# A change to a kernel

A Trainium2 kernel in raw Bass. Each change is traced through the code before it is run; then its result is given, and at the end why.

## The inputs

From the reference program:

~~~python
D_MODEL = 1024
BATCH = 1
SEQ = 256
DEPTH = 2
BLOCK = 128
MLA_HEADS = 8
MLA_NOPE = 64
MLA_ROPE = 32
MLA_V = 64
MLA_Q_RANK = 256
MLA_KV_RANK = 128
ROPE_BASE = 10000.0
CONV_CH = 256
CONV_GROUPS = 4
CONV_WIDTH = 31
SWA_HEADS = 4
SWA_KV_HEADS = 2
SWA_HEAD_DIM = 64
WINDOW = 128
MLA_OUT = MLA_HEADS * MLA_V
SWA_OUT = SWA_HEADS * SWA_HEAD_DIM
D_MIX = MLA_OUT + CONV_CH + SWA_OUT
IN_SPLITS = (MLA_Q_RANK, MLA_KV_RANK, MLA_ROPE, 2 * CONV_CH,
             SWA_HEADS * SWA_HEAD_DIM, SWA_KV_HEADS * SWA_HEAD_DIM, SWA_KV_HEADS * SWA_HEAD_DIM)
D_IN = 256 + 128 + 32 + 512 + 256 + 128 + 128
N_SUBKEYS = 128
N_EXPERTS = N_SUBKEYS * N_SUBKEYS
PEER_HEADS = 8
PEER_QDIM = 256
PEER_TOPK = 16
DN_ALPHA = (2 * DEPTH) ** 0.25
DN_BETA = (8 * DEPTH) ** -0.25
EPS = 1e-6
ADA_SCALE = 0.1
kernel_name = "hybrid_mla_conformer_swa_peer_deepnorm"
_drawn_inputs = setup_inputs
def setup_inputs(seed: int = 0) -> dict:
    key = jax.random.key(seed)
    ks = jax.random.split(key, 32)
    f32 = jnp.float32
    L, D = DEPTH, D_MODEL
    def nrm(k, shape, scale):
        return jax.random.normal(k, shape, f32) * scale
    def gain(k, shape):
        return 1.0 + 0.02 * jax.random.normal(k, shape, f32)
    return {
        "x": nrm(ks[0], (BATCH, SEQ, D), 1.0),
        "c": nrm(ks[1], (BATCH, D), 1.0),
        "w_ada": nrm(ks[2], (L, D, 6 * D), ADA_SCALE * D ** -0.5),
        "b_ada": nrm(ks[3], (L, 6 * D), 0.02),
        "w_in": nrm(ks[4], (L, D, D_IN), D ** -0.5),
        "g_q": gain(ks[5], (L, MLA_Q_RANK)),
        "w_uq": nrm(ks[6], (L, MLA_Q_RANK, MLA_HEADS * (MLA_NOPE + MLA_ROPE)), MLA_Q_RANK ** -0.5),
        "g_kv": gain(ks[7], (L, MLA_KV_RANK)),
        "w_ukv": nrm(ks[8], (L, MLA_KV_RANK, MLA_HEADS * (MLA_NOPE + MLA_V)), MLA_KV_RANK ** -0.5),
        "w_dw": nrm(ks[9], (L, CONV_WIDTH, CONV_CH), CONV_WIDTH ** -0.5),
        "b_dw": nrm(ks[10], (L, CONV_CH), 0.02),
        "g_conv": gain(ks[11], (L, CONV_CH)),
        "b_conv": nrm(ks[12], (L, CONV_CH), 0.02),
        "w_pw": nrm(ks[13], (L, CONV_CH, CONV_CH), CONV_CH ** -0.5),
        "b_pw": nrm(ks[14], (L, CONV_CH), 0.02),
        "sinks": nrm(ks[15], (L, SWA_HEADS), 1.0),
        "w_o": nrm(ks[16], (L, D_MIX, D), DN_BETA * D_MIX ** -0.5),
        "g_ln1": gain(ks[17], (L, D)),
        "b_ln1": nrm(ks[18], (L, D), 0.02),
        "w_pq": nrm(ks[19], (L, D, PEER_HEADS * PEER_QDIM), D ** -0.5),
        "sub_keys": nrm(ks[20], (L, PEER_HEADS, 2, N_SUBKEYS, PEER_QDIM // 2), (PEER_QDIM // 2) ** -0.5),
        "u_tab": nrm(ks[21], (L, N_EXPERTS, D), D ** -0.5),
        "v_tab": nrm(ks[22], (L, N_EXPERTS, D), DN_BETA),
        "g_ln2": gain(ks[23], (L, D)),
        "b_ln2": nrm(ks[24], (L, D), 0.02),
    }
def setup_inputs(seed=0):
    import zlib
    import numpy as np
    out = dict(_drawn_inputs(seed))
    spreads = {}
    factors = {'g_q': 4.278, 'g_kv': 3.329, 'g_conv': 2.699, 'b_conv': 3.123, 'sinks': 5.752}
    for name, (base, spread) in spreads.items():
        noise = np.random.default_rng([zlib.crc32(name.encode()), seed]).standard_normal(out[name].shape)
        drawn = base * np.exp(spread * noise) if base else spread * noise
        out[name] = __import__('jax').numpy.asarray(drawn.astype(out[name].dtype))
    for name, factor in factors.items():
        out[name] = (out[name] * factor).astype(out[name].dtype)
    return out
~~~

## The kernel

This version passes the check below. Parts that the changes do not touch are left out, as marked.

~~~python
import concourse.bass as bass
from concourse import mybir
from concourse.alu_op_type import AluOpType as ALU
from contextlib import ExitStack
F32 = mybir.dt.float32
U32 = mybir.dt.uint32
ACT = mybir.ActivationFunctionType
AX = mybir.AxisListType
P = 128
LAYERS = 2
D = 1024
SEQ = 256
TB = SEQ // P
KC = D // P
Q_RANK, KV_RANK, ROPE, CONV, TAPS = 256, 128, 32, 256, 31
MH, NOPE, MV = 8, 64, 64
QK = NOPE + ROPE
SH, SKV, SD = 4, 2, 64
AH = MH + SH
O_CQ, O_CKV, O_KR, O_CONV = 0, 256, 384, 416
O_QS, O_KS, O_VS = 928, 1184, 1312
D_IN = 1440
PROJ_N = D_IN // 3
CC = CONV // P
PAD = TAPS - 1
PH, PK, TOPK, NSUB = 8, 128, 16, 128
NEXP = NSUB * NSUB
GROUPS = PH * TB
ADA_N = 6 * D // GROUPS
ALPHA = float((2 * LAYERS) ** 0.25)
EPS = 1e-6
MLA_SCALE = float(QK) ** -0.5
SWA_SCALE = float(SD) ** -0.5
LOWEST = -3.0e38
MASKED = -1.0e30
SH1, SC1, GT1, SH2, SC2, GT2 = range(6)
RECTS = [(0, 1, 16), (1, 1, 8), (2, 2, 5), (4, 4, 3), (8, 8, 1)]
NCAND = sum(na * nb for _, na, nb in RECTS)
C_ID = 0
C_FULL = C_ID + P
C_BAND = C_FULL + 2 * P
C_COS = C_BAND + 2 * P
C_SIN = C_COS + TB * ROPE // 2
C_IOTA = C_SIN + TB * ROPE // 2
C_ONES = C_IOTA + NCAND
C_HALF = C_ONES + P
C_END = C_HALF + 2
UR = 4
VR = 4
SPAN = 4
PICKS = GROUPS * TOPK
U_TURN = PICKS + UR
V_TURN = PICKS + VR
DVE_STEPS = 35
PICK_PARTS = 8
SMALL_LOADS = 10
ADA_C = ADA_N // P
ADA_FIRST = 6
COLS_B = 6 * KC
GT1_ROW, SC2_ROW, SH2_ROW, GT2_ROW = range(4)
TICK = [None]
def hold(eng, sem, value):
    eng.wait_ge(sem, value)
    if not isinstance(value, int):
        eng.sem_inc(TICK[0], 1)
class Chain:
    def __init__(self, eng, sem):
        self.eng, self.sem, self.base, self.n = eng, sem, 0, 0
    def __call__(self, ins):
        ins.then_inc(self.sem, 1)
        self.n += 1
    def sync(self):
        hold(self.eng, self.sem, self.base + self.n)
def retrieval_loop(eng, body, chain=None, steps=0):
    spans = GROUPS // SPAN
    start = chain.base + chain.n if chain else 0
    with eng.Fori(0, spans - 1) as it:
        for j in range(SPAN):
            if chain:
                chain.base, chain.n = it * (SPAN * steps) + (start + j * steps), 0
            body(it, it * SPAN + j, j, False)
            if chain:
                assert chain.n == steps, chain.n
    if chain:
        chain.base, chain.n = start + (spans - 1) * SPAN * steps, 0
    for j in range(SPAN):
        body(spans - 1, (spans - 1) * SPAN + j, j, True)
def build(nc, x, c, w_ada, b_ada, w_in, g_q, w_uq, g_kv, w_ukv, w_dw, b_dw, g_conv, b_conv, w_pw,
          b_pw, sinks, w_o, g_ln1, b_ln1, w_pq, sub_keys, u_tab, v_tab, g_ln2, b_ln2, consts, out):
    ctx = ExitStack()
    with ctx:
        def sb(name, shape, dt=F32):
            return ctx.enter_context(nc.sbuf_tensor(name, shape, dt))
        cst = sb("cst", [P, C_END])
        win = sb("win", [P, KC * D_IN])
        ring = sb("ring", [P, UR + VR, D])
# ... lines 97 to 99 left out
        modc = sb("modc", [P, LAYERS, COLS_B])
# ... lines 101 to 107 left out
        ccol = sb("ccol", [P, KC])
# ... lines 109 to 129 left out
        eidf = sb("eidf", [P, TOPK])
        best = sb("best", [P, TB, TOPK])
        nbest = sb("nbest", [P, TB])
        warm = sb("warm", [P, TB])
        uidx = sb("uidx", [P, TB, TOPK], U32)
        vidx = sb("vidx", [P, TB, TOPK], U32)
        gexp = sb("gexp", [P, TB, TOPK])
        gsum = sb("gsum", [P, TB])
        ginv = sb("ginv", [P, TB])
        dots = sb("dots", [P, TB, TOPK])
        gel = sb("gel", [P, TB, TOPK])
        coef = sb("coef", [P, TB, TOPK])
        diag = sb("diag", [P, VR, P])
        ident = cst[:, C_ID:C_ID + P]
        full_mask = cst[:, C_FULL:C_FULL + 2 * P]
        band_mask = cst[:, C_BAND:C_BAND + 2 * P]
# ... lines 146 to 148 left out
        zero_row = cst[0:1, C_FULL:C_FULL + P]
        any_row = cst[0:1, 0:512]
        iota_row = cst[:, C_IOTA:C_IOTA + NCAND]
        def view(t, lo, *shape):
            n = 1
            for d in shape:
                n *= d
            ap = t[:, lo:lo + n]
            if len(shape) == 2:
                return ap.rearrange("p (a b) -> p a b", a=shape[0])
            if len(shape) == 3:
                return ap.rearrange("p (a b c) -> p a b c", a=shape[0], b=shape[1])
            return ap
        def rows(ap, parts, shape):
            return ap[0:parts].rearrange("p (a b) -> p a b", a=shape)
        def over(ap, n):
            return ap.unsqueeze(1).to_broadcast([P, n, ap.shape[1]])
        def each(ap, n):
            return ap.unsqueeze(2).to_broadcast([P, ap.shape[1], n])
        win_w = view(win, 0, KC, D_IN)
        wo_w = view(wo, 0, KC, D)
        lnr = lnr3[:, 0:2, :]
        ada_w = [view(wo, t * KC * ADA_N, KC, ADA_N) for t in range(2)]
# ... lines 172 to 187 left out
        S = view(win, 5632, AH, 2 * P)
# ... lines 189 to 197 left out
        eq = view(junk, 0, TOPK // 2, NCAND)
        pb = [ctx.enter_context(nc.psum_tensor(f"pb{i}", [P, 512], F32)) for i in range(8)]
        Y = [(pb[0], pb[1]), (pb[2], pb[3])]
        Q_BANK, QS_BANK, ADA_BANK = pb[4], pb[5], (pb[6], pb[7])
        def mcol(l, part, k):
            return modc[:, l, part * KC + k:part * KC + k + 1]
        sum_batches = [(range(ADA_FIRST), pb[6]), (range(6, 12), pb[2]), (range(12, 13), pb[7]), (range(13, 16), pb[0])]
        sums_behind_projection = {1: (6,), 2: (7,), 3: (8,), 4: (9,), 5: (10, 11)}
        sums_behind_qkv, sums_behind_scores = (12,), (13, 14, 15)
        POOL_CHUNKS, POOL_BATCH = 6, 4
        IN_SPAN = POOL_CHUNKS + 1
        def in_span(j):
            left, groups = GROUPS - IN_SPAN, SPAN - 1
            return range(IN_SPAN + left * j // groups, IN_SPAN + left * (j + 1) // groups) if j < groups else range(0)
        def ada_tile(i):
            lo = KC * ADA_N
            return (view(win, 0, KC, ADA_N), view(win, lo, KC, ADA_N), view(win, 2 * lo, KC, ADA_N),
                    view(rr, 0, KC, ADA_N), view(rr, lo, KC, ADA_N))[i] if i < 5 else ada_w[i % 2]
        def pool_tile(i):
            tiles = (view(lnr3[:, :, :].rearrange("p a n -> p (a n)"), 0, KC, ADA_N), ada_w[0], ada_w[1])
            return tiles[(0, 0, 0, 1, 2, 0)[i]]
        def pool_place(i):
            if i < POOL_BATCH:
                return mods[:, :, :].rearrange("p a n -> p (a n)")[:, i * ADA_N:(i + 1) * ADA_N]
            return view(rr, 6976 + (i - POOL_BATCH) * ADA_N, ADA_N)
        def terms_place(i):
            if i == 14:
                return view(rr, 6976 + 2 * ADA_N, ADA_N)
            return h[:, i % 2, (i // 2 % 2) * 512:(i // 2 % 2) * 512 + ADA_N]
# ... lines 227 to 230 left out
        conv_col_made conv_act conv_pw_made conv_pw_out sc_made mask_out max_ready exp_out pT_made
        pT_out o_made o_out oT_made oT_out mix_made ln1_done h2_ready h2T_made h2T_out sk_made sk_out
        gained var_ready root_out q_made q_out qT_made qT_out s_made s_out wpq_in0 wpq_in1 idx_ready picks_ready
        gate_out u_used gelu_out coef_ready vidx_ready diag_ready v_used y_made ln2_done
        out_stored""".split()
        s = {n: ctx.enter_context(nc.semaphore(n)) for n in names}
        TICK[0] = s["tick"]
        first_in = [ctx.enter_context(nc.semaphore(f"first_in{i}")) for i in range(ADA_FIRST)]
        u_in = [ctx.enter_context(nc.semaphore(f"u_in{i}")) for i in range(UR)]
        v_in = [ctx.enter_context(nc.semaphore(f"v_in{i}")) for i in range(VR)]
# ... lines 241 to 244 left out
        def _(sp):
            sp.dma_start(cst[:, :], consts).then_inc(s["consts_in"], 16)
            sp.dma_start(ccol[:, :], c.rearrange("b (k p) -> p (b k)", p=P), allow_slow_non_contiguous=True).then_inc(s["c_in"], 16)
            def load_small(l):
                got = s["small_in"]
                sp.dma_start(wuq, w_uq[l].rearrange("(k p) n -> p k n", p=P)).then_inc(got, 16)
                sp.dma_start(wukv, w_ukv[l]).then_inc(got, 16)
                sp.dma_start(wpw, w_pw[l].rearrange("(k p) n -> p k n", p=P)).then_inc(got, 16)
                sp.dma_start(cols[:, 0:2], g_q[l].rearrange("(k p) -> p k", p=P), allow_slow_non_contiguous=True).then_inc(got, 16)
                sp.dma_start(cols[:, 2:3], g_kv[l].rearrange("(k p) -> p k", p=P), allow_slow_non_contiguous=True).then_inc(got, 16)
                for j, w in enumerate((b_dw, g_conv, b_conv, b_pw)):
                    sp.dma_start(cols[:, 3 + 2 * j:5 + 2 * j], w[l].rearrange("(k p) -> p k", p=P),
                                 allow_slow_non_contiguous=True).then_inc(got, 16)
                sp.dma_start(sinkb[:, :], sinks[l:l + 1, :].to_broadcast([P, SH])).then_inc(got, 16)
            def wpq_load(l, hd):
                src = w_pq[l].rearrange("(k p) n -> p k n", p=P)[:, :, hd * 2 * PK:(hd + 1) * 2 * PK]
                sp.dma_start(wpq_w[hd % 2], src).then_inc(s[f"wpq_in{hd % 2}"], 16)
            def ln_load(l, gain, offset):
                for j, w in enumerate((gain, offset)):
                    sp.dma_start(lnr[:, j, :], w[l:l + 1, :].to_broadcast([P, D])).then_inc(s["ln_in"], 16)
# ... lines 265 to 269 left out
            def chunk_load(i):
                got = first_in[i] if i < ADA_FIRST else s[f"ada_in{i % 2}"]
                sp.dma_start(ada_tile(i), w_ada[0].rearrange("(k p) n -> p k n", p=P)[:, :, i * ADA_N:(i + 1) * ADA_N]
                             ).then_inc(got, 16)
            def next_load(i, to, got):
                sp.dma_start(to, w_ada[1].rearrange("(k p) n -> p k n", p=P)[:, :, i * ADA_N:(i + 1) * ADA_N]
                             ).then_inc(got, 16)
            def pool_load(i):
                next_load(i, pool_tile(i), s[f"pool_in{i % 3}"])
# ... lines 279 to 352 left out
        def _(pool):
            asked = gained = 0
            def reciprocal_roots(lo, n, times):
                nonlocal asked
                for _ in range(times):
                    asked += 1
                    pool.wait_ge(s["var_ready"], asked)
                    nc.gpsimd.tensor_tensor(stat[:, lo:lo + n], stat[:, lo:lo + n],
                                            cst[:, C_HALF:C_HALF + n], ALU.pow).then_inc(s["root_out"], 1)
# ... lines 362 to 375 left out
            def gain_and_offset(t, done):
                nonlocal gained
                nc.gpsimd.tensor_tensor(xs[:, t, :], xs[:, t, :], lnr[:, 0, :], ALU.mult).then_inc(s["gained"], 1)
                gained += 1
                pool.wait_ge(s["gained"], gained)
                nc.gpsimd.tensor_tensor(xs[:, t, :], xs[:, t, :], lnr[:, 1, :], ALU.add).then_inc(done, 1)
            for l in range(LAYERS):
# ... lines 383 to 397 left out
                def gather_u(i, t, k):
                    hold(pool, s["u_used"], i * TOPK + (U_TURN * l + k + 1))
                    nc.gpsimd.indirect_dma_start(
                        out=ring[:, k % UR, :], out_offset=None, in_=u_flat,
                        in_offset=bass.IndirectOffsetOnAxis(ap=uidx[:, t, k:k + 1], axis=0)
                    ).then_inc(u_in[k % UR], 16)
                def gather_v(i, t, k):
                    hold(pool, s["v_used"], i * TOPK + (V_TURN * l + k + 1))
                    nc.gpsimd.indirect_dma_start(
                        out=ring[:, UR + k % VR, :], out_offset=None, in_=v_flat,
                        in_offset=bass.IndirectOffsetOnAxis(ap=vidx[:, t, k:k + 1], axis=0)
                    ).then_inc(v_in[k % VR], 16)
                def body(it, i, j, last):
                    more = not (last and j == SPAN - 1)
                    if more:
                        hold(pool, s["idx_ready"], i + (GROUPS * l + 2))
                    hold(pool, s["vidx_ready"], i + (GROUPS * l + 1))
                    for k in range(TOPK):
                        if more:
                            gather_u(i + 1, (j + 1) % TB, k)
                        gather_v(i, j % TB, k)
                pool.wait_ge(s["idx_ready"], GROUPS * l + 1)
                for k in range(TOPK):
                    gather_u(0, 0, k)
# ... lines 422 to 429 left out
        def _(act):
            copy = nc.scalar.copy
            f = nc.scalar.activation
            def sums_out(n):
                chunks, bank = sum_batches[n]
                act.wait_ge(s["ada_made"], chunks[-1] + 1)
                lo, m = chunks[0] * ADA_C, len(chunks) * ADA_C
                copy(modc[:, 0, lo:lo + m], bank[:, 0:m]).then_inc(s["ada_out"], len(chunks))
            def pool_sums_out(n, bank):
                lo, hi = ((0, POOL_BATCH), (POOL_BATCH, POOL_CHUNKS))[n]
                act.wait_ge(s["pool_made"], n + 1)
                copy(modc[:, 1, lo * ADA_C:hi * ADA_C], bank[:, 0:(hi - lo) * ADA_C]).then_inc(s["pool_out"], 1)
            def late_out(i):
                act.wait_ge(s["late_made"], i - POOL_CHUNKS + 1)
                copy(modc[:, 1, i * ADA_C:(i + 1) * ADA_C], ADA_BANK[i % 2][:, 0:ADA_C]).then_inc(s["late_out"], 1)
            def rows_out(l, part, banks):
                act.wait_ge(s["rep_made"], 4 * l + part + 1)
                for n in range(2):
                    e = copy(mods[:, part, n * 512:(n + 1) * 512], banks[n][:, :])
                e.then_inc(s["rep_out"], 1)
            act.wait_ge(s["c_in"], 16)
            f(ccol[:, :], ccol[:, :], ACT.Silu).then_inc(s["cs_ready"], 1)
            act.wait_ge(s["cols_made"], 1)
            nb, nl = LAYERS * COLS_B, 4 * LAYERS * KC
            copy(colT[:, 0:nb], pb[0][:, 0:nb])
            copy(colT[:, nb:nb + nl], pb[1][:, 0:nl]).then_inc(s["cols_out"], 1)
            sums_out(0)
            for l in range(LAYERS):
# ... lines 458 to 554 left out
                for b in range(4):
                    act.wait_ge(s["sk_made"], 4 * l + b + 1)
                    copy(skT[:, 4 * b:4 * b + 4, :], rows(pb[4 + b], P, 4)).then_inc(s["sk_out"], 1)
                def query_out(g):
                    hold(act, s["q_made"], g + (GROUPS * l + 1))
                    copy(qrow[:, :], Q_BANK[:, 0:2 * PK]).then_inc(s["q_out"], 1)
                    hold(act, s["qT_made"], g + (GROUPS * l + 1))
                    copy(qT2[:, :, :], rows(QS_BANK[:, 0:2 * P], P, 2)).then_inc(s["qT_out"], 1)
                def scores_out(g, t):
                    hold(act, s["s_made"], g + (GROUPS * l + 1))
                    copy(sc[:, t, :, :], rows(QS_BANK[:, 2 * P:4 * P], P, 2)).then_inc(s["s_out"], 1)
                def gate_exp(g, t):
                    hold(act, s["picks_ready"], g + (GROUPS * l + 1))
                    f(gexp[:, t, :], best[:, t, :], ACT.Exp, bias=nbest[:, t:t + 1],
                      accum_out=gsum[:, t:t + 1]).then_inc(s["gate_out"], 1)
                    f(warm[:, t:t + 1], cst[:, C_HALF:C_HALF + 1], ACT.Gelu)
                def gelu(g, t):
                    hold(act, s["u_used"], g * TOPK + (U_TURN * l + UR + TOPK))
                    f(gel[:, t, :], dots[:, t, :], ACT.Gelu).then_inc(s["gelu_out"], 1)
                def diagonals(i, t, ks):
                    for k in ks:
                        hold(act, s["v_used"], i * TOPK + (V_TURN * l + k + 1))
                        f(diag[:, k % VR, :], ident, ACT.Copy, scale=coef[:, t, k:k + 1]
                          ).then_inc(s["diag_ready"], 1)
                def body(it, i, j, last):
                    t = j % TB
                    hold(act, s["coef_ready"], i + (GROUPS * l + 1))
                    asks = not (last and j + 3 >= SPAN)
                    diagonals(i, t, range(12))
                    if asks:
                        query_out(i + 3)
                    diagonals(i, t, (12,))
                    if asks:
                        hold(act, s["idx_ready"], i + (GROUPS * l + 2))
                        scores_out(i + 3, (j + 3) % TB)
                    diagonals(i, t, (13,))
                    if not (last and j + 2 >= SPAN):
                        gate_exp(i + 2, t)
                    diagonals(i, t, (14, 15))
                    if last and l == 0:
                        for n in in_span(j):
                            late_out(n)
                    if not (last and j + 1 >= SPAN):
                        gelu(i + 1, (j + 1) % TB)
                for g in range(3):
# ... lines 600 to 609 left out
                    if g == 2:
                        act.wait_ge(s["idx_ready"], GROUPS * l + 1)
                    scores_out(g, t)
                rows_out(l, GT2_ROW, ADA_BANK)
                gate_exp(0, 0)
                gate_exp(1, 1)
                gelu(0, 0)
# ... lines 617 to 621 left out
        def _(dve):
# ... lines 623 to 641 left out
            def gain_and_offset(to, t, gain, offset, done):
                chain(v.tensor_tensor(to[:, t, :], xs[:, t, :], gain, ALU.mult))
                chain.sync()
                v.tensor_tensor(to[:, t, :], to[:, t, :], offset, ALU.add).then_inc(done, 1)
            def add_offsets(l, lo, hi):
                chain(v.tensor_tensor(modc[:, l, lo:hi], modc[:, l, lo:hi],
                                      colT[:, l * COLS_B + lo:l * COLS_B + hi], ALU.add))
                chain.sync()
            def ln_cols(which, l):
                lo = LAYERS * COLS_B + (which * LAYERS + l) * KC
                return colT[:, lo:lo + KC]
            def fold(l, scale, shift, gain, offset):
                scale = modc[:, l, scale * KC:(scale + 1) * KC]
                shift = modc[:, l, shift * KC:(shift + 1) * KC]
                chain(v.scalar_tensor_tensor(lift[:, :], scale, 1.0, offset, ALU.add, ALU.mult))
                chain.sync()
                chain(v.tensor_tensor(shift, shift, lift[:, :], ALU.add))
                chain(v.scalar_tensor_tensor(scale, scale, 1.0, gain, ALU.add, ALU.mult))
                chain.sync()
            def norm_stats(src, n):
                parts = max(1, n // 512)
                for q in range(parts):
                    chain(v.bn_stats(stat[:, 6 * q:6 * q + 6], src[:, q * (n // parts):(q + 1) * (n // parts)]))
                chain.sync()
                chain(v.bn_aggr(stat[:, 12:14], stat[:, 0:6 * parts]))
                chain.sync()
                v.tensor_scalar(stat[:, 13:14], stat[:, 13:14], EPS, None, ALU.add).then_inc(s["var_ready"], 1)
                roots[0] += 1
                dve.wait_ge(s["root_out"], roots[0])
# ... lines 671 to 693 left out
            for l in range(LAYERS):
# ... lines 695 to 845 left out
                def picks(g, t, part):
                    chain.sync()
                    if part == 0:
                        hold(dve, s["s_out"], g + (GROUPS * l + 1))
                        for q in range(2):
                            chain(v.max(top[:, q, 0:8], sc[:, t, q, :]))
                        chain.sync()
                        for q in range(2):
                            chain(v.max_index(topi[:, q, 0:8], top[:, q, 0:8], sc[:, t, q, :]))
                    elif part == 1:
                        for q in range(2):
                            chain(v.match_replace(sc[:, t, q, :], top[:, q, 0:8], sc[:, t, q, :], LOWEST))
                        chain.sync()
                        for q in range(2):
                            chain(v.max(top[:, q, 8:16], sc[:, t, q, :]))
                    elif part == 2:
                        for q in range(2):
                            chain(v.max_index(topi[:, q, 8:16], top[:, q, 8:16], sc[:, t, q, :]))
                        pairs(cand, top)
                        chain.sync()
                        chain(v.tensor_copy(topf[:, :, :], topi[:, :, :]))
                        chain(v.max(best[:, t, 0:8], cand[:, :]))
                    elif part == 3:
                        chain(v.tensor_scalar(topf[:, 0, :], topf[:, 0, :], float(NSUB), float(NEXP * l),
                                              ALU.mult, ALU.add))
                        chain(v.max_index(pos[:, 0:8], best[:, t, 0:8], cand[:, :]))
                        chain.sync()
                        chain(v.match_replace(cand[:, :], best[:, t, 0:8], cand[:, :], LOWEST))
                        pairs(cide, topf)
                    elif part == 4:
                        chain(v.max(best[:, t, 8:16], cand[:, :]))
                        chain.sync()
                        chain(v.max_index(pos[:, 8:16], best[:, t, 8:16], cand[:, :]))
                        v.tensor_scalar(nbest[:, t:t + 1], best[:, t, 0:1], -1.0, None, ALU.mult
                                        ).then_inc(s["picks_ready"], 1)
                        chain.sync()
                        chain(v.tensor_copy(posf[:, :], pos[:, :]))
                    elif part < 7:
                        lo = (part - 5) * (TOPK // 2)
                        cut = slice(lo, lo + TOPK // 2)
                        chain(v.tensor_tensor(eq, each(posf[:, cut], NCAND), over(iota_row, TOPK // 2), ALU.is_equal))
                        chain.sync()
                        chain(v.tensor_tensor(eq, eq, over(cide[:, :], TOPK // 2), ALU.mult))
                        chain.sync()
                        chain(v.tensor_reduce(eidf[:, cut], eq, AX.X, ALU.add))
                    else:
                        v.tensor_copy(uidx[:, t, :], eidf[:, :]).then_inc(s["idx_ready"], 1)
                def pairs(to, of):
                    lo = 0
                    for a, na, nb in RECTS:
                        chain(v.tensor_tensor(rows(to[:, lo:lo + na * nb], P, na), each(of[:, 0, a:a + na], nb),
                                              over(of[:, 1, 0:nb], na), ALU.add))
                        lo += na * nb
                def product(g, t, k):
                    uses = TOPK // UR
                    hold(dve, u_in[k % UR], (g * uses) * 16 + 16 * (GROUPS * uses * l + k // UR + 1))
                    v.scalar_tensor_tensor(ring[:, k % UR, :], ring[:, k % UR, :], 1.0, h[:, t, :], ALU.mult,
                                           ALU.mult, accum_out=dots[:, t, k:k + 1]).then_inc(s["u_used"], 1)
                def coefficients(g, t):
                    hold(dve, s["gate_out"], g + (GROUPS * l + 1))
                    chain(v.reciprocal(ginv[:, t:t + 1], gsum[:, t:t + 1]))
                    hold(dve, s["gelu_out"], g + (GROUPS * l + 1))
                    chain.sync()
                    v.scalar_tensor_tensor(coef[:, t, :], gel[:, t, :], ginv[:, t:t + 1], gexp[:, t, :],
                                           ALU.mult, ALU.mult).then_inc(s["coef_ready"], 1)
                def body(it, i, j, last):
                    t = (j + 1) % TB
                    if not (last and j + 1 >= SPAN):
                        for k in range(TOPK):
                            product(i + 1, t, k)
                            if k == 4:
                                hold(dve, s["v_used"], i * TOPK + (V_TURN * l + VR))
                                hold(dve, s["idx_ready"], i + (GROUPS * l + 2))
                                v.tensor_copy(vidx[:, t, :], uidx[:, t, :]).then_inc(s["vidx_ready"], 1)
                            if k < PICK_PARTS and not (last and j + 2 >= SPAN):
                                picks(i + 2, j % TB, k)
                        coefficients(i + 1, t)
                dve.wait_ge(s["h2_ready"], TB * (l + 1))
                for part in range(PICK_PARTS):
                    picks(0, 0, part)
                dve.sem_inc(s["u_used"], UR)
                dve.wait_ge(s["idx_ready"], GROUPS * l + 1)
                v.tensor_copy(vidx[:, 0, :], uidx[:, 0, :]).then_inc(s["vidx_ready"], 1)
                for k in range(TOPK):
                    product(0, 0, k)
                    if k < PICK_PARTS:
# ... lines 932 to 934 left out
                dve.wait_ge(s["ln1_done"], TB * (l + 1))
                dve.wait_ge(s["rep_out"], 4 * l + GT2_ROW + 1)
                if l + 1 < LAYERS:
                    dve.wait_ge(s["pool_out"], 2)
                    dve.wait_ge(s["late_out"], GROUPS - POOL_CHUNKS)
                    add_offsets(l + 1, 0, COLS_B)
                    fold(l + 1, SC1, SH1, ln_cols(2, l), ln_cols(3, l))
# ... lines 942 to 945 left out
                for t in range(TB):
                    dve.wait_ge(s["y_made"], TB * l + t + 1)
                    if l + 1 < LAYERS:
                        layer_norm(t, Y[t], mods[:, GT2_ROW, :], s["xn_ready"])
# ... lines 950 to 954 left out
        def _(pe):
            mm = nc.tensor.matmul
            tr = nc.tensor.transpose
            def late(i):
                pe.wait_ge(s[f"late_in{i % 2}"], 16 * ((i - POOL_CHUNKS) // 2 + 1))
                if i > POOL_CHUNKS + 1:
                    pe.wait_ge(s["late_out"], i - POOL_CHUNKS - 1)
                for m in range(ADA_C):
                    for k in range(KC):
                        e = mm(ADA_BANK[i % 2][:, m:m + 1], ada_w[i % 2][:, k, m * P:(m + 1) * P], ccol[:, k:k + 1],
                               start=k == 0, stop=k == KC - 1)
                e.then_inc(s["late_made"], 1)
            def pool_sums(chunks, bank):
                pe.wait_ge(s["pool_terms"], chunks[-1] + 1)
                for q in chunks:
                    for m in range(ADA_C):
                        col = (q - chunks[0]) * ADA_C + m
                        e = mm(bank[:, col:col + 1], pool_place(q)[:, m * P:(m + 1) * P], ones_col, start=True, stop=True)
                e.then_inc(s["pool_made"], 1)
            def sums(chunks):
                for i in chunks:
                    batch, bank = next(b for b in sum_batches if i in b[0])
                    pe.wait_ge(s["terms_ready"], i + 1)
                    for m in range(ADA_C):
                        col = (i - batch[0]) * ADA_C + m
                        e = mm(bank[:, col:col + 1], terms_place(i)[:, m * P:(m + 1) * P], ones_col, start=True, stop=True)
                    e.then_inc(s["ada_made"], 1)
            def spread(l, part, of, banks):
                for k in range(KC):
                    e = mm(banks[k // 4][:, (k % 4) * P:(k % 4 + 1) * P], mcol(l, of, k).to_broadcast([P, P]), ident,
                           start=True, stop=True)
                e.then_inc(s["rep_made"], 1)
# ... lines 987 to 989 left out
            n = 4 * LAYERS * KC
            tr(pb[1][:, 0:n], raw_ln, ident[0:n, 0:n]).then_inc(s["cols_made"], 1)
            sums(range(ADA_FIRST))
            pe.wait_ge(s["cols_out"], 1)
            for l in range(LAYERS):
# ... lines 995 to 1077 left out
                def scores(t, a, to):
                    n = P if t == 0 else 2 * P
                    q_, k_, w = (qTh[0:QK, a], kTh[0:QK, a], QK) if a < MH else \
                        (qsT[0:SD, a - MH], ksT[0:SD, (a - MH) // 2], SD)
                    return mm(to, q_[:, t * P:(t + 1) * P], k_[:, 0:n], start=True, stop=True)
# ... lines 1083 to 1097 left out
                def outputs(t):
                    for a in range(AH):
                        to = pb[0][:, a * MV:(a + 1) * MV] if a < MH else pb[1][:, (a - MH) * SD:(a - MH + 1) * SD]
                        for kb in range(0 if t else 1, 2):
                            blk = t if kb else 0
                            val = vrows[blk][:, a, :] if a < MH else \
                                proj[:, blk, O_VS + (a - MH) // 2 * SD:O_VS + ((a - MH) // 2 + 1) * SD]
                            e = mm(to, pT[:, a, kb, :], val, start=kb == 0 or t == 0, stop=kb == 1)
                    e.then_inc(s["o_made"], 1)
# ... lines 1107 to 1139 left out
                def output_product(t, n, ks, first=False, last=False):
                    for k in ks:
                        e = mm(pb[2 * t + n][:, :], oT[:, k, t * P:(t + 1) * P], wo_w[:, k, n * 512:(n + 1) * 512],
                               start=first and k == ks[0], stop=last and k == ks[-1])
                    return e
# ... lines 1145 to 1170 left out
                spread(l, SH2_ROW, SH2, pb[5:7])
                output_product(1, 1, range(KC), first=True, last=True).then_inc(s["mix_made"], 1)
                if l == 0:
                    pe.wait_ge(s["hn_ready"], 1)
# ... lines 1175 to 1181 left out
                pe.wait_ge(s["sk_out"], 4 * (l + 1))
                def query_products(g, t, slot, turn, ks):
                    if ks[0] == 0:
                        hold(pe, s[f"wpq_in{slot}"], turn)
                        if not (isinstance(g, int) and g == 0):
                            hold(pe, s["s_out"], g + GROUPS * l)
                    for k in ks:
                        e = mm(Q_BANK[:, 0:2 * PK], hT[:, k, t * P:(t + 1) * P], wpq_w[slot][:, k, :],
                               start=k == 0, stop=k == KC - 1)
                    if ks[-1] == KC - 1:
                        e.then_inc(s["q_made"], 1)
                def query_transposes(g):
                    hold(pe, s["q_out"], g + (GROUPS * l + 1))
                    for q in range(2):
                        e = tr(QS_BANK[:, q * P:(q + 1) * P], qrow[:, q * PK:(q + 1) * PK], ident)
                    e.then_inc(s["qT_made"], 1)
                def query_scores(g, head):
                    hold(pe, s["qT_out"], g + (GROUPS * l + 1))
                    for q in range(2):
                        keys = skT[:, bass.ds(head * 2 + q, 1), :].rearrange("p a n -> p (a n)")
                        e = mm(QS_BANK[:, (2 + q) * P:(3 + q) * P], qT2[:, q, :], keys, start=True, stop=True)
                    e.then_inc(s["s_made"], 1)
                def weigh(i, t, k):
                    uses = TOPK // VR
                    hold(pe, v_in[k % VR], (i * uses) * 16 + 16 * (GROUPS * uses * l + k // VR + 1))
                    hold(pe, s["diag_ready"], i * TOPK + (PICKS * l + k + 1))
                    for n in range(2):
                        e = mm(Y[t][n][:, :], diag[:, k % VR, :], ring[:, UR + k % VR, n * 512:(n + 1) * 512],
                               start=False, stop=False)
                    e.then_inc(s["v_used"], 1)
                def body(it, i, j, last):
                    t = j % TB
                    asks = not (last and j + 3 >= SPAN)
                    hd = (j + 3) // TB
                    for k in range(TOPK):
                        if asks and 4 <= k < 8:
                            query_products(i + 3, (j + 3) % TB, hd % 2,
                                           it * 16 + 16 * (PH // 2 * l + (j + 3) // SPAN + 1),
                                           range(2 * k - 8, 2 * k - 6))
                        weigh(i, t, k)
                        if asks and k == 8:
                            query_transposes(i + 3)
                        if asks and k == 9:
                            query_scores(i + 3, it * (SPAN // TB) + hd)
                        if last and l == 0 and k in (7, 10, 13)[:len(in_span(j))]:
                            late(in_span(j)[(k - 7) // 3])
                    if last and j >= SPAN - TB:
                        for n in range(2):
                            e = mm(Y[t][n][:, :], zero_row, any_row, start=False, stop=True)
                        e.then_inc(s["y_made"], 1)
                for g in range(3):
                    t = g % TB
# ... lines 1234 to 1241 left out
                    query_products(g, t, (g // TB) % 2, 16 * (PH // 2 * l + 1), range(KC))
                    query_transposes(g)
                    query_scores(g, g // TB)
                for t in range(TB):
                    for n in range(2):
                        e = mm(Y[t][n][:, :], zero_row, any_row, start=True, stop=False)
                spread(l, GT2_ROW, GT2, ADA_BANK)
                pe.wait_ge(s["rep_out"], 4 * l + GT2_ROW + 1)
                if l == 0:
                    for i in range(POOL_CHUNKS, IN_SPAN):
                        late(i)
                pe.sem_inc(s["v_used"], VR)
                retrieval_loop(pe, body)
def shape_constants(np):
    k = np.zeros((P, C_END), np.float32)
    i, j = np.arange(P)[:, None], np.arange(P)[None, :]
    k[:, C_ID:C_ID + P] = i == j
    own = np.where(j <= i, 0.0, MASKED)
    k[:, C_FULL + P:C_FULL + 2 * P] = own
    k[:, C_BAND:C_BAND + P] = np.where(j > i, 0.0, MASKED)
    k[:, C_BAND + P:C_BAND + 2 * P] = own
    half = ROPE // 2
    inv = (1.0 / (np.float32(10000.0) ** (np.arange(0, ROPE, 2, dtype=np.float32) / np.float32(ROPE)))).astype(np.float32)
    for t in range(TB):
        ang = (np.arange(t * P, (t + 1) * P, dtype=np.float32)[:, None] * inv[None, :]).astype(np.float32)
        k[:, C_COS + t * half:C_COS + (t + 1) * half] = np.cos(ang)
        k[:, C_SIN + t * half:C_SIN + (t + 1) * half] = np.sin(ang)
    k[:, C_IOTA:C_IOTA + NCAND] = np.arange(NCAND)
    k[:, C_ONES:C_ONES + P] = 1.0
    k[:, C_HALF:C_HALF + 2] = -0.5
    return k
_INS = ["x", "c", "w_ada", "b_ada", "w_in", "g_q", "w_uq", "g_kv", "w_ukv", "w_dw", "b_dw", "g_conv", "b_conv",
        "w_pw", "b_pw", "sinks", "w_o", "g_ln1", "b_ln1", "w_pq", "sub_keys", "u_tab", "v_tab", "g_ln2", "b_ln2"]
def kernel(**inputs):
# ... lines 1276 to 1281 left out
    for name in _INS:
        a = _np.ascontiguousarray(inputs[name])
        arrays[f"in_{name}"] = a
        args.append(nc.dram_tensor(f"in_{name}", a.shape, _mybir.dt.from_np(a.dtype), kind="ExternalInput").ap())
    k = shape_constants(_np)
    arrays["in_consts"] = k
    args.append(nc.dram_tensor("in_consts", k.shape, _mybir.dt.float32, kind="ExternalInput").ap())
    args.append(nc.dram_tensor("out_0", (1, SEQ, D), _mybir.dt.float32, kind="ExternalOutput").ap())
# ... lines 1290 to 1293 left out
~~~

## The check

Each version is built for the chip and then run in the instruction-level simulator with its race detector on. The run must end, and the outputs must be finite and agree with the reference within bounds. A version can fail by a data race, a semaphore race, a deadlock, NaN or inf, wrong values, a read of memory that it has not written, or a refusal by the build. The simulator fills memory that was never written with NaN and refuses most reads of bytes that still belong to an earlier tile.

## Change 1, to the kernel above

~~~diff
--- before.py
+++ after.py
@@ -44,14 +44,22 @@
 C_IOTA = C_SIN + TB * ROPE // 2
 C_ONES = C_IOTA + NCAND
 C_HALF = C_ONES + P
-C_END = C_HALF + 2
+TOKS = P // TOPK
+RUNS = P // TOKS
+QUAD = 32
+PER_QUAD = QUAD // TOKS
+C_LOW = C_HALF + 2
+C_HIGH = C_LOW + TOKS
+C_COLUMN = C_HIGH + RUNS
+C_END = C_COLUMN + PER_QUAD * QUAD
+Z_IDX, Z_COEF = 2 * P, 2 * P + RUNS
 UR = 4
 VR = 4
 SPAN = 4
 PICKS = GROUPS * TOPK
 U_TURN = PICKS + UR
 V_TURN = PICKS + VR
-DVE_STEPS = 35
+DVE_STEPS = 36
 PICK_PARTS = 8
 SMALL_LOADS = 10
 ADA_C = ADA_N // P
@@ -132,14 +140,16 @@
         nbest = sb("nbest", [P, TB])
         warm = sb("warm", [P, TB])
         uidx = sb("uidx", [P, TB, TOPK], U32)
-        vidx = sb("vidx", [P, TB, TOPK], U32)
+        vidx = sb("vidx", [P, TB, RUNS], U32)
         gexp = sb("gexp", [P, TB, TOPK])
         gsum = sb("gsum", [P, TB])
         ginv = sb("ginv", [P, TB])
         dots = sb("dots", [P, TB, TOPK])
         gel = sb("gel", [P, TB, TOPK])
         coef = sb("coef", [P, TB, TOPK])
-        diag = sb("diag", [P, VR, P])
+        spread_idx = sb("spread_idx", [P, TOKS, TOPK])
+        spread_coef = sb("spread_coef", [P, TOKS, TOPK])
+        place = sb("place", [P, TB, RUNS, QUAD])
         ident = cst[:, C_ID:C_ID + P]
         full_mask = cst[:, C_FULL:C_FULL + 2 * P]
         band_mask = cst[:, C_BAND:C_BAND + 2 * P]
@@ -149,6 +159,9 @@
         zero_row = cst[0:1, C_FULL:C_FULL + P]
         any_row = cst[0:1, 0:512]
         iota_row = cst[:, C_IOTA:C_IOTA + NCAND]
+        low_mask = cst[:, C_LOW:C_LOW + TOKS]
+        high_mask = cst[:, C_HIGH:C_HIGH + RUNS]
+        column_mask = cst[:, C_COLUMN:C_COLUMN + PER_QUAD * QUAD].rearrange("p (s m) -> p s m", s=PER_QUAD)
         def view(t, lo, *shape):
             n = 1
             for d in shape:
@@ -199,6 +212,8 @@
         pb = [ctx.enter_context(nc.psum_tensor(f"pb{i}", [P, 512], F32)) for i in range(8)]
         Y = [(pb[0], pb[1]), (pb[2], pb[3])]
         Q_BANK, QS_BANK, ADA_BANK = pb[4], pb[5], (pb[6], pb[7])
+        def run_of(k):
+            return PER_QUAD * (k % (P // QUAD)) + k // (P // QUAD)
         def mcol(l, part, k):
             return modc[:, l, part * KC + k:part * KC + k + 1]
         sum_batches = [(range(ADA_FIRST), pb[6]), (range(6, 12), pb[2]), (range(12, 13), pb[7]), (range(13, 16), pb[0])]
@@ -231,7 +246,7 @@
         conv_col_made conv_act conv_pw_made conv_pw_out sc_made mask_out max_ready exp_out pT_made
         pT_out o_made o_out oT_made oT_out mix_made ln1_done h2_ready h2T_made h2T_out sk_made sk_out
         gained var_ready root_out q_made q_out qT_made qT_out s_made s_out wpq_in0 wpq_in1 idx_ready picks_ready
-        gate_out u_used gelu_out coef_ready vidx_ready diag_ready v_used y_made ln2_done
+        gate_out u_used gelu_out coef_ready vidx_ready idx_spread idx_turned coef_turned place_ready v_used y_made ln2_done
         out_stored""".split()
         s = {n: ctx.enter_context(nc.semaphore(n)) for n in names}
         TICK[0] = s["tick"]
@@ -405,7 +420,7 @@
                     hold(pool, s["v_used"], i * TOPK + (V_TURN * l + k + 1))
                     nc.gpsimd.indirect_dma_start(
                         out=ring[:, UR + k % VR, :], out_offset=None, in_=v_flat,
-                        in_offset=bass.IndirectOffsetOnAxis(ap=vidx[:, t, k:k + 1], axis=0)
+                        in_offset=bass.IndirectOffsetOnAxis(ap=vidx[:, t, run_of(k):run_of(k) + 1], axis=0)
                     ).then_inc(v_in[k % VR], 16)
                 def body(it, i, j, last):
                     more = not (last and j == SPAN - 1)
@@ -571,26 +586,15 @@
                 def gelu(g, t):
                     hold(act, s["u_used"], g * TOPK + (U_TURN * l + UR + TOPK))
                     f(gel[:, t, :], dots[:, t, :], ACT.Gelu).then_inc(s["gelu_out"], 1)
-                def diagonals(i, t, ks):
-                    for k in ks:
-                        hold(act, s["v_used"], i * TOPK + (V_TURN * l + k + 1))
-                        f(diag[:, k % VR, :], ident, ACT.Copy, scale=coef[:, t, k:k + 1]
-                          ).then_inc(s["diag_ready"], 1)
                 def body(it, i, j, last):
                     t = j % TB
-                    hold(act, s["coef_ready"], i + (GROUPS * l + 1))
                     asks = not (last and j + 3 >= SPAN)
-                    diagonals(i, t, range(12))
                     if asks:
                         query_out(i + 3)
-                    diagonals(i, t, (12,))
-                    if asks:
                         hold(act, s["idx_ready"], i + (GROUPS * l + 2))
                         scores_out(i + 3, (j + 3) % TB)
-                    diagonals(i, t, (13,))
                     if not (last and j + 2 >= SPAN):
                         gate_exp(i + 2, t)
-                    diagonals(i, t, (14, 15))
                     if last and l == 0:
                         for n in in_span(j):
                             late_out(n)
@@ -890,6 +894,10 @@
                         chain(v.tensor_reduce(eidf[:, cut], eq, AX.X, ALU.add))
                     else:
                         v.tensor_copy(uidx[:, t, :], eidf[:, :]).then_inc(s["idx_ready"], 1)
+                        if not (isinstance(g, int) and g == 0):
+                            hold(dve, s["idx_turned"], g + GROUPS * l)
+                        v.tensor_tensor(spread_idx[:, :, :], over(eidf[:, :], TOKS), each(low_mask, TOPK), ALU.mult
+                                        ).then_inc(s["idx_spread"], 1)
                 def pairs(to, of):
                     lo = 0
                     for a, na, nb in RECTS:
@@ -906,17 +914,33 @@
                     chain(v.reciprocal(ginv[:, t:t + 1], gsum[:, t:t + 1]))
                     hold(dve, s["gelu_out"], g + (GROUPS * l + 1))
                     chain.sync()
-                    v.scalar_tensor_tensor(coef[:, t, :], gel[:, t, :], ginv[:, t:t + 1], gexp[:, t, :],
-                                           ALU.mult, ALU.mult).then_inc(s["coef_ready"], 1)
+                    chain(v.scalar_tensor_tensor(coef[:, t, :], gel[:, t, :], ginv[:, t:t + 1], gexp[:, t, :],
+                                                 ALU.mult, ALU.mult))
+                    chain.sync()
+                    v.tensor_tensor(spread_coef[:, :, :], over(coef[:, t, :], TOKS), each(low_mask, TOPK), ALU.mult
+                                    ).then_inc(s["coef_ready"], 1)
+                def turn_indices(g, t):
+                    hold(dve, s["idx_turned"], g + (GROUPS * l + 1))
+                    v.tensor_copy(vidx[:, t, :], Q_BANK[:, Z_IDX:Z_IDX + RUNS]).then_inc(s["vidx_ready"], 1)
+                def placements(g, t):
+                    hold(dve, s["coef_turned"], g + (GROUPS * l + 1))
+                    for c in range(P // QUAD):
+                        lo = c * PER_QUAD
+                        e = v.tensor_tensor(place[:, t, lo:lo + PER_QUAD, :], column_mask,
+                                            each(Q_BANK[:, Z_COEF + lo:Z_COEF + lo + PER_QUAD], QUAD), ALU.mult)
+                    e.then_inc(s["place_ready"], 1)
                 def body(it, i, j, last):
                     t = (j + 1) % TB
+                    if last and j + 1 >= SPAN:
+                        placements(i, j % TB)
                     if not (last and j + 1 >= SPAN):
                         for k in range(TOPK):
                             product(i + 1, t, k)
+                            if k == 0:
+                                placements(i, j % TB)
                             if k == 4:
                                 hold(dve, s["v_used"], i * TOPK + (V_TURN * l + VR))
-                                hold(dve, s["idx_ready"], i + (GROUPS * l + 2))
-                                v.tensor_copy(vidx[:, t, :], uidx[:, t, :]).then_inc(s["vidx_ready"], 1)
+                                turn_indices(i + 1, t)
                             if k < PICK_PARTS and not (last and j + 2 >= SPAN):
                                 picks(i + 2, j % TB, k)
                         coefficients(i + 1, t)
@@ -924,8 +948,7 @@
                 for part in range(PICK_PARTS):
                     picks(0, 0, part)
                 dve.sem_inc(s["u_used"], UR)
-                dve.wait_ge(s["idx_ready"], GROUPS * l + 1)
-                v.tensor_copy(vidx[:, 0, :], uidx[:, 0, :]).then_inc(s["vidx_ready"], 1)
+                turn_indices(0, 0)
                 for k in range(TOPK):
                     product(0, 0, k)
                     if k < PICK_PARTS:
@@ -1201,18 +1224,32 @@
                         keys = skT[:, bass.ds(head * 2 + q, 1), :].rearrange("p a n -> p (a n)")
                         e = mm(QS_BANK[:, (2 + q) * P:(3 + q) * P], qT2[:, q, :], keys, start=True, stop=True)
                     e.then_inc(s["s_made"], 1)
+                def turn_index(g):
+                    hold(pe, s["idx_spread"], g + (GROUPS * l + 1))
+                    if not (isinstance(g, int) and g == 0):
+                        hold(pe, s["vidx_ready"], g + GROUPS * l)
+                    mm(Q_BANK[:, Z_IDX:Z_IDX + RUNS], spread_idx[:, :, :].rearrange("p a k -> p (a k)"), high_mask,
+                       start=True, stop=True).then_inc(s["idx_turned"], 1)
+                def turn_coef(g):
+                    hold(pe, s["coef_ready"], g + (GROUPS * l + 1))
+                    mm(Q_BANK[:, Z_COEF:Z_COEF + RUNS], spread_coef[:, :, :].rearrange("p a k -> p (a k)"), high_mask,
+                       start=True, stop=True).then_inc(s["coef_turned"], 1)
                 def weigh(i, t, k):
                     uses = TOPK // VR
+                    if k == 0:
+                        hold(pe, s["place_ready"], i + (GROUPS * l + 1))
                     hold(pe, v_in[k % VR], (i * uses) * 16 + 16 * (GROUPS * uses * l + k // VR + 1))
-                    hold(pe, s["diag_ready"], i * TOPK + (PICKS * l + k + 1))
+                    lo = QUAD * (run_of(k) // PER_QUAD)
                     for n in range(2):
-                        e = mm(Y[t][n][:, :], diag[:, k % VR, :], ring[:, UR + k % VR, n * 512:(n + 1) * 512],
-                               start=False, stop=False)
+                        e = mm(Y[t][n][lo:lo + QUAD, :], place[:, t, run_of(k), :],
+                               ring[:, UR + k % VR, n * 512:(n + 1) * 512],
+                               start=False, stop=False, tile_position=(0, lo))
                     e.then_inc(s["v_used"], 1)
                 def body(it, i, j, last):
                     t = j % TB
                     asks = not (last and j + 3 >= SPAN)
                     hd = (j + 3) // TB
+                    turn_coef(i)
                     for k in range(TOPK):
                         if asks and 4 <= k < 8:
                             query_products(i + 3, (j + 3) % TB, hd % 2,
@@ -1221,6 +1258,8 @@
                         weigh(i, t, k)
                         if asks and k == 8:
                             query_transposes(i + 3)
+                        if k == 11 and not (last and j + 2 >= SPAN):
+                            turn_index(i + 2)
                         if asks and k == 9:
                             query_scores(i + 3, it * (SPAN // TB) + hd)
                         if last and l == 0 and k in (7, 10, 13)[:len(in_span(j))]:
@@ -1242,6 +1281,7 @@
                     query_products(g, t, (g // TB) % 2, 16 * (PH // 2 * l + 1), range(KC))
                     query_transposes(g)
                     query_scores(g, g // TB)
+                turn_index(0)
                 for t in range(TB):
                     for n in range(2):
                         e = mm(Y[t][n][:, :], zero_row, any_row, start=True, stop=False)
@@ -1251,6 +1291,7 @@
                     for i in range(POOL_CHUNKS, IN_SPAN):
                         late(i)
                 pe.sem_inc(s["v_used"], VR)
+                turn_index(1)
                 retrieval_loop(pe, body)
 def shape_constants(np):
     k = np.zeros((P, C_END), np.float32)
@@ -1269,6 +1310,10 @@
     k[:, C_IOTA:C_IOTA + NCAND] = np.arange(NCAND)
     k[:, C_ONES:C_ONES + P] = 1.0
     k[:, C_HALF:C_HALF + 2] = -0.5
+    k[:, C_LOW:C_LOW + TOKS] = i % TOKS == np.arange(TOKS)[None, :]
+    k[:, C_HIGH:C_HIGH + RUNS] = i // TOKS == np.arange(RUNS)[None, :]
+    m = np.arange(PER_QUAD * QUAD)[None, :]
+    k[:, C_COLUMN:C_END] = m % QUAD == TOKS * (m // QUAD) + i // TOPK
     return k
 _INS = ["x", "c", "w_ada", "b_ada", "w_in", "g_q", "w_uq", "g_kv", "w_ukv", "w_dw", "b_dw", "g_conv", "b_conv",
         "w_pw", "b_pw", "sinks", "w_o", "g_ln1", "b_ln1", "w_pq", "sub_keys", "u_tab", "v_tab", "g_ln2", "b_ln2"]
~~~

### Trace

1. Hunks in order.
   - Constants: TOKS=8, RUNS=16, QUAD=32, PER_QUAD=4; `cst` gains 8+16+128 columns; Z_IDX=256, Z_COEF=272; DVE_STEPS becomes 36.
   - Buffers: `vidx` is now [P,2,16] in turned layout; `diag` goes; `spread_idx`, `spread_coef` and `place` arrive, with three mask views and `run_of`.
   - Semaphores: `diag_ready` goes; `idx_spread`, `idx_turned`, `coef_turned` and `place_ready` arrive.
   - Pool: `gather_v` reads column `run_of(k)`.
   - ACT: `diagonals` and the `coef_ready` hold go.
   - DVE: part 7 writes `spread_idx`, `coefficients` writes `spread_coef`, and `turn_indices` and `placements` read Q_BANK (pb[4]).
   - PE: `turn_index` and `turn_coef` write Q_BANK; `weigh` writes 32 partitions of Y.
   - Host: mask values.

2. Layout. `spread_idx[p,a,k]` holds idx[p,k] where p%8==a. The matmul with `high_mask` (p//8==run) gives Z[16a+k, run] = idx[8·run+a, k]. Each output element is a single nonzero term. Column `run` therefore gathers all 16 experts of 8 tokens. `column_mask` for slot s puts partition i at column 8s+i//16. With run=4c+s the token is 32c+8s+a, so column 8s+a in quadrant c is correct. `run_of(k)=4*(k%4)+k//4` gives k=0→0, 1→4, 5→5, 15→15 and hits each run once. `lo=32*(k%4)` equals 32·(run//4). The values agree.

3. Operands. `placements` has one SBUF and one PSUM tensor input, both [128,4,32], which respects the one-PSUM-input limit on VectorE. `turn_indices` reads fp32 PSUM and writes u32 SBUF. `weigh` has K=128, M=32, and its output starts at partition 0/32/64/96, matching `tile_position=(0, lo)`. The bits of each Y bank are set on all quadrants by the `start=True` zero matmul, so `start=False` accumulates. GpSimd touches only `vidx` in SBUF.

4. Steps count. `coefficients` gains one `chain(...)`; the `spread_coef` write and the two new functions are not chained. 35+1=36, so `assert chain.n == steps` holds.

5. Does losing `hold(dve, s["idx_ready"], i + ...)` leave the `eidf` read unordered against its rewrite in part 5? In body i, `turn_indices(i+1)` at k=4 waits `idx_turned`, which follows `idx_spread` for i+1, so the spread has read `eidf`. The `uidx` copy is waited on by Pool, whose gather `product(i+1,0)` awaits through `u_in`. Both reads precede part 5 at k=5.

6. Waits in trips. Layer 0 start: PE `turn_index(0)` needs `idx_spread`≥1 from `picks(0)`, which needs only `s_out`≥1. DVE `turn_indices(0)` needs `idx_turned`≥1. `turn_index(1)` needs `idx_spread`≥2 and `vidx_ready`≥1. Part 7 of g=1 needs `idx_turned`≥1. In body 0, `turn_coef(0)` needs `coef_ready`≥1 from the start section (partly left out), and `placements(0)` needs `coef_turned`≥1 before `weigh(0,0)`. At k=11 `turn_index(2)` needs `idx_spread`≥3 from DVE k=7 and `vidx_ready`≥2 from DVE k=4. Those need u gathers up to 7, which wait only for weights up to about k=2. No cycle. Middle trip i=3: part 7 of g=5 needs `idx_turned`≥5, from PE body 2. Last: `turn_index` stops at j+2>=SPAN, as `picks` does, and `placements(15)` runs in the early branch. No deadlock found.

7. Reuse of SBUF. `spread_coef` for i+1 is written after `placements(i)` saw `coef_turned` i+1, so PE has read the old one. `place[:, t]` for i replaces i-2; `turn_coef(i)` completed after all `weigh(i-2, ...)`, since matmuls complete in program order. `vidx[:, t]` for i+1 replaces i-1; `v_used` ≥ 16i+VR (layer 0) shows gathers through i-1 are consumed. These close.

8. Q_BANK, turns against DVE reads. `turn_coef(i+1)` waits `coef_ready`, which DVE raises after `turn_indices(i+1)`. `turn_index(i+2)` at k=11 waits `vidx_ready` i+2, after that read, and PE passed `place_ready` for i. Against ACT: `query_scores` at k=9 waited `qT_out`, after `query_out` read the bank. These turns are ordered.

9. Q_BANK, `query_products` against `turn_indices`. Does anything hold PE's writes of Q_BANK[:,0:256] at k=4..7 of body i until DVE has read Q_BANK[:,256:272] for i+1? The waits of `query_products(i+3)` are `wpq_in` and `s_out` ≥ i+3. The latter means `scores_out(i+2)`, made in ACT body i-1, whose hold is `idx_ready` ≥ i+1. None comes from `vidx_ready` i+2. `place_ready` ≥ i+1 is raised at DVE k=0, four products before the read.

10. Could the v gathers supply the missing edge? `weigh(i,6)`, the last before the k=7 products, needs `gather_v(i,6)`, issued after `gather_u(i+1,6)`, whose hold is `u_used` ≥ 16(i+1)+7. With the initial UR=4 that means product(i+1,2) is done. `turn_indices(i+1)` follows product(i+1,4). Gathers for group i need only `vidx_ready` ≥ i+1. In reverse, DVE's `v_used` ≥ 16i+4 shows only group i-1 consumed, so DVE does not wait for PE's k=4 to 7 either. Neither direction is ordered.

11. Numbers for i=0: after `place_ready`=1 PE may weigh 0..3 and issue `query_products(3,...)` into pb[4] while DVE, after product(1,4), copies pb[4] columns 256:272 over all 128 partitions. Both sides are paced by the same alternating Pool gathers, k=4 against k=4, so overlap is plausible each trip. The bytes differ, but the bank and all four quadrants are the same. The Trainium skill (PSUM, bank collisions) states that a TensorE write with a VectorE access to one bank and quadrant at once is an error even at disjoint columns, and that guarding must be by bank.

12. A second pair: ACT `query_out(i+3)` copies Q_BANK[:,0:256] after `q_made`; its wait has no relation to `turn_indices(i+1)` either. The same skill page counts read against read of two engines as a collision. Before the change only PE and ACT used this bank in the retrieval loop, ordered by `q_made`, `q_out` and `s_out`.

13. Accumulation bits: `start=True` of `query_products` clears bits of the bank, not data, so Z_IDX survives. No turn falls between k=4 and k=7, so the 8-step sum is intact. Values would be right in a run that ignored the collision.

14. Space: +608 (`cst`) +4096 (`place`) +1024 (spreads) −2048 (`diag`) = 3680 bytes per partition; the total cannot be formed with the allocations left out.

15. Weighing: layout, steps, semaphore counts and SBUF reuse hold. The standing fault is the unordered same-bank access on pb[4], PE or ACT against DVE `turn_indices`, possible from the first loop trip. A bank conflict is the forecast; the remaining doubt is whether the access times actually meet or the detector judges by bytes.

Verdict before the run: it fails with a data race (chance of passing: 36 in 100).

### Result

The version failed with a data race.

~~~text
PsumBankConflict: PSUM bank conflict (core 0): DVE READ(pb4) and the earlier PE WRITE(pb4) both use PSUM bank 4, partitions 0-31, and nothing orders them: the earlier instruction is PE instruction #493 and engine DVE is only synchronized with PE instructions through #483.
Prior Instruction I-7845 :  PE Matmult out=[dt.float32@pb4_set:[[512, 128], [1, 256]]] in=[dt.float32@wpq_set+2304:[[4096, 128], [1, 256]], dt.float32@hT_set+384:[[2048, 128], [1, 128]]] start_tensor_calc=False stop_tensor_calc=False tile_size=(128, 128) tile_position=(0, 0) 
Current Instruction I-4613 : DVE TensorCopy out=[dt.uint32@vidx_set+16:[[32, 128], [1, 16]]] in=[dt.float32@pb4_set+256:[[512, 128], [1, 16]]]  update:S[vidx_ready]++1
~~~

## Trying a fix

Step 9 found it: the message's PE write of columns 0:256 is `query_products`, its DVE read at 256 `turn_indices`, its bank `pb[4]`. PE must wait for `vidx_ready`. A hold inside `query_products` would deadlock the preamble's g = 2; `body` avoids that and orders step 12's `query_out` through `q_made`.

~~~diff
--- before.py
+++ after.py
@@ -1252,4 +1252,6 @@
                     turn_coef(i)
                     for k in range(TOPK):
+                        if asks and k == 4:
+                            hold(pe, s["vidx_ready"], i + (GROUPS * l + 2))
                         if asks and 4 <= k < 8:
                             query_products(i + 3, (j + 3) % TB, hd % 2,
~~~

PE starts `query_products(i+3)` only after `turn_indices(i+1)` has read the bank, and `query_out` follows through `q_made`. The new risk is a deadlock: DVE must reach k = 4 with PE stopped before `weigh(i, 4)`. The gathers it needs ask only for weights of group i-1, and `turn_index(i+1)` ran one body earlier, so no cycle appears. No space is added; a later fault hidden by this early stop remains possible. Chance of passing: 82 in 100.

The patched version passed the check.

The passing run reported no unordered access to bank 4 in the simulator (the patched version was not run on a chip). It cures the fault and keeps the whole change. PE gives up running `weigh(i, 4)` and the products ahead of DVE's read. A hold inside `query_products`, guarded to spare the preamble, would give the same order (not run). For i = 0, `turn_index(1)` runs before `retrieval_loop(pe, body)`, not "one body earlier".

## Why change 1 failed

The deciding rule is per bank and quadrant, as the message and the Trainium skill's PSUM page state it, so disjoint columns give no protection. Before the change DVE filled `vidx` from `uidx`, both in SBUF, and in the retrieval loop the products had no DVE reader in their bank to wait for. On a chip the accesses, if they meet in time, raise `PSUM_COLLISION` and the read can return wrong data (not run).

The trace in hindsight. Step 9 decided it, by listing what `query_products` waits for and finding no `vidx_ready` among it; step 10 excluded the gathers as a hidden edge in both directions, and step 11 named the pair for the first trip. Steps 9 and 10 hold.

The result settles the closing doubt of step 15: the detector judges by bank and partitions, not bytes, and asks for order rather than a meeting in time. The second pair of step 12, ACT `query_out` against `turn_indices`, was not reported; in the patched version the same hold orders it. Step 14 left the space total open because allocations are left out; the build got past it. Step 6 leaned on a start section partly left out; the patched version ran to its end.

To carry over. When a small matmul result is put in spare columns of a PSUM bank that another stream writes, and a new engine reads it, check that waits, direct or through other engines, order that read against every access by another engine to the same bank and a shared 32-partition quadrant, since disjoint columns do not separate them.
